# A change to a kernel

A Trainium2 kernel in raw Bass. Each change is traced through the code before it is run; then its result is given, and at the end why.

## The inputs

From the reference program:

~~~python
D_MODEL = 1024
BATCH = 1
SEQ = 1024
DEPTH = 1
CTX_LEN = 256
GRID_W = 64
N_HEADS = 16
N_KV_HEADS = 4
HEAD_DIM = 64
Q_GROUP = N_HEADS // N_KV_HEADS
WINDOW = 128
BLOCK = 128
N_FOURIER_GROUPS = 4
FOURIER_GROUP_DIM = 128
FOURIER_WIDTH = N_FOURIER_GROUPS * FOURIER_GROUP_DIM
D_FF = 2816
ROPE_BASE = 10000.0
AXIS_ROT_DIM = HEAD_DIM // 2
N_MOD = 9
RMS_EPS = 1e-6
NEG_INF = -1e30
ATTN_Q_W = N_HEADS * HEAD_DIM
ATTN_KV_W = N_KV_HEADS * HEAD_DIM
Q_OFF = 0
K_OFF = Q_OFF + ATTN_Q_W
V_OFF = K_OFF + ATTN_KV_W
U_OFF = V_OFF + ATTN_KV_W
GA_OFF = U_OFF + FOURIER_WIDTH
GF_OFF = GA_OFF + D_MODEL
D_IN = GF_OFF + D_MODEL
kernel_name = "hybrid_dit_window_gqa_fnet_macaron"
_drawn_inputs = setup_inputs
def setup_inputs(seed: int = 0) -> dict:
    key = jax.random.key(seed)
    ks = jax.random.split(key, 24)
    f32 = jnp.float32
    def dense(k, shape, fan_in, gain=1.0):
        return jax.random.normal(k, shape, f32) * (gain * fan_in ** -0.5)
    def gain_vec(k, shape):
        return 1.0 + 0.05 * jax.random.normal(k, shape, f32)
    return {
        "x": jax.random.normal(ks[0], (BATCH, SEQ, D_MODEL), f32),
        "c": jax.random.normal(ks[1], (BATCH, D_MODEL), f32),
        "ctx": jax.random.normal(ks[2], (BATCH, CTX_LEN, D_MODEL), f32),
        "c_ctx": jax.random.normal(ks[3], (D_MODEL,), f32),
        "w_ada": dense(ks[4], (DEPTH, D_MODEL, N_MOD * D_MODEL), D_MODEL, 0.5),
        "b_ada": 0.02 * jax.random.normal(ks[5], (DEPTH, N_MOD * D_MODEL), f32),
        "g_ffn1": gain_vec(ks[6], (DEPTH, D_MODEL)),
        "w_ffn1_in": dense(ks[7], (DEPTH, D_MODEL, 2 * D_FF), D_MODEL),
        "w_ffn1_out": dense(ks[8], (DEPTH, D_FF, D_MODEL), D_FF),
        "g_mix": gain_vec(ks[9], (DEPTH, D_MODEL)),
        "w_in": dense(ks[10], (DEPTH, D_MODEL, D_IN), D_MODEL),
        "attn_sink": 0.5 * jax.random.normal(ks[11], (DEPTH, N_HEADS), f32),
        "w_attn_branch": dense(ks[12], (DEPTH, ATTN_Q_W, D_MODEL), ATTN_Q_W),
        "w_fourier_branch": dense(ks[13], (DEPTH, FOURIER_WIDTH, D_MODEL), FOURIER_WIDTH),
        "w_out": dense(ks[14], (DEPTH, D_MODEL, D_MODEL), D_MODEL),
        "g_ffn2": gain_vec(ks[15], (DEPTH, D_MODEL)),
        "w_ffn2_in": dense(ks[16], (DEPTH, D_MODEL, 2 * D_FF), D_MODEL),
        "w_ffn2_out": dense(ks[17], (DEPTH, D_FF, D_MODEL), D_FF),
        "g_final": gain_vec(ks[18], (D_MODEL,)),
    }
def setup_inputs(seed=0):
    import zlib
    import numpy as np
    out = dict(_drawn_inputs(seed))
    spreads = {}
    factors = {'ctx': 4.984,
     'b_ada': 3.753,
     'g_ffn1': 7.214,
     'g_mix': 8.0,
     'attn_sink': 8.0,
     'g_ffn2': 7.734}
    for name, (base, spread) in spreads.items():
        noise = np.random.default_rng([zlib.crc32(name.encode()), seed]).standard_normal(out[name].shape)
        drawn = base * np.exp(spread * noise) if base else spread * noise
        out[name] = __import__('jax').numpy.asarray(drawn.astype(out[name].dtype))
    for name, factor in factors.items():
        out[name] = (out[name] * factor).astype(out[name].dtype)
    return out
~~~

## The kernel

This version passes the check below. Parts that the changes do not touch are left out, as marked.

~~~python
from contextlib import ExitStack
import concourse.bass as bass
from concourse import mybir
ACT = mybir.ActivationFunctionType
ALU = mybir.AluOpType
AX = mybir.AxisListType
F32 = mybir.dt.float32
R32 = mybir.dt.float32r
P = 128
D = 1024
KD = D // P
SEQ, CTX = 1024, 256
NT = 512
# ... lines 14 to 17 left out
NB = SEQ // P
NKT = (SEQ + CTX) // P
NG = 4
# ... lines 21 to 28 left out
PAN_KV = PAN_FOU + NG + NB
# ... lines 30 to 33 left out
PAN_END = PAN_FFN2 + 6 * NPAIR
FIL_FFN1 = 1
FIL_FOU = FIL_FFN1 + 36 * NPAIR
FIL_KV = FIL_FOU + (2 + NB) * NG + NB - 1 + NG
FIL_ATT = FIL_KV + 18
# ... lines 39 to 45 stand in the diff
def build(nc, T):
    with ExitStack() as ctx:
        base = 16512
        def at(name, off, shape, dt=F32):
            return nc.alloc_sbuf_tensor_at(name, shape, dt, offset=base + off)
        def sem(name):
            return ctx.enter_context(nc.semaphore(name))
        HH, HL = 0, 32768
        RING = 65536
        CON = RING + 6 * 4096
        POOL = CON + 6272
# ... lines 57 to 59 left out
        whi = [at(f"whi{s}", RING + (2 + s) * 4096, [P, D], R32) for s in range(2)]
        wlo = [at(f"wlo{s}", RING + (4 + s) * 4096, [P, D], R32) for s in range(2)]
# ... lines 62 to 65 left out
        gateT = at("gateT", c, [P, 3, KD, 2]); c += 192
# ... lines 67 to 69 left out
        ones = at("ones", c, [P, P]); c += 512
        ident = at("ident", c, [P, P]); c += 512
        identR = at("identR", c, [P, P], R32); c += 512
        mask_f = at("mask_f", c, [P, 2, P]); c += 1024
        maskR = at("maskR", c, [P, 2, P], R32); c += 1024
        altR = at("altR", c, [P, 2], R32); c += 32
        alt_f = at("alt_f", c, [P, 2]); c += 32
        sink_f = at("sink_f", c, [P, 16, 2]); c += 128
        sink_r = at("sink_r", c, [P, 16]); c += 64
        sinkH = at("sinkH", c, [P, 16, 2], R32); c += 128
        sinkL = at("sinkL", c, [P, 16, 2], R32); c += 128
        rows = at("rows", c, [NROW, P]); c += 512
        assert c <= POOL, c - POOL
        x_lat = at("x_lat", POOL, [P, KD, SEQ])
        x_ctx = at("x_ctx", POOL + 32768, [P, KD, CTX])
        Ch = at("Ch", POOL + 40960, [P, KD, CTX], R32)
        Cl = at("Cl", POOL + 49152, [P, KD, CTX], R32)
        NRM = POOL + 57344
        sq = [at(f"sq{s}", NRM + 2048 * s, [P, NT]) for s in range(2)]
# ... lines 89 to 94 stand in the diff
        rstd = [at(f"rstd{b}", GB + 32768 + 2048 * b, [P, NT]) for b in range(3)]
        x_in = at("x_in", HH, [P, NKT, D])
        ada = [at(f"ada{s}", GB + 4096 * s, [P, D]) for s in range(8)]
        adaH = whi + [at(f"adaH{s}", HL + 8192 + 4096 * s, [P, D], R32) for s in range(2)]
        adaL = wlo + [at(f"adaL{s}", HL + 16384 + 4096 * s, [P, D], R32) for s in range(2)]
        mod_row = at("mod_row", NRM, [4, D])
        condS = at("condS", NRM + 12288, [P, KD, 4], R32)
        pick = at("pick", NRM + 12544, [4, 2])
        xcH = at("xcH", POOL, [P, NG, NB, 2 * P], R32)
        xcL = at("xcL", GB + 8192, [P, NG, NB, 2 * P], R32)
        chan_f = at("chan_f", POOL + 32768, [P, 2 * P])
        chanH = at("chanH", POOL + 33792, [P, 2 * P], R32)
        chanL = at("chanL", POOL + 34816, [P, 2 * P], R32)
# ... lines 108 to 115 stand in the diff
        sinT = at("sinT", ROPE + 4096, [P, SEQ])
        swp = [at(f"swp{s}", ROPE + 8192 + 2048 * s, [P, NT]) for s in range(2)]
        rot = [at(f"rot{s}", ROPE + 12288 + 2048 * s, [P, NT]) for s in range(2)]
        kH = [at(f"kH{s}", POOL + 2048 * s, [P, NT], R32) for s in range(2)]
        kL = [at(f"kL{s}", POOL + 4096 + 2048 * s, [P, NT], R32) for s in range(2)]
        vT = [at(f"vT{s}", POOL + 8192 + 5120 * s, [P, NKT, P]) for s in range(2)]
        vS = [at(f"vS{s}", POOL + 18432 + 10240 * s, [P, 2, NKT, 2, HEAD], R32) for s in range(2)]
        o = POOL
        keyH = at("keyH", o, [P, SEQ + CTX], R32); o += 5120
        keyL = at("keyL", o, [P, SEQ + CTX], R32); o += 5120
# ... lines 126 to 154 left out
        mergedH = [Yh[:, k, :] for k in range(YK)] + [at(f"YhE{k}", POOL + 32768 + 8192 * k, [P, SEQ], R32)[:, :] for k in range(2)]
        mergedL = [Yl[:, k, :] for k in range(YK)] + [at(f"YlE{k}", POOL + 36864 + 8192 * k, [P, SEQ], R32)[:, :] for k in range(2)]
        oT = at("oT", HH, [P, KD, SEQ])
        orow = [at(f"orow{s}", HL + 4096 * s, [P, D]) for s in range(2)]
        ps = ctx.enter_context(nc.psum_tensor("ps", [P, 8, NT], F32))
        x_scr = nc.dram_tensor("x_scr", [P, KD, SEQ], F32).ap()
        f_scr = nc.dram_tensor("f_scr", [NG, 2, P, SEQ], R32).ap()
# ... lines 162 to 164 left out
        rows_in = sem("rows_in"); const_in = sem("const_in")
        x_tile_in = [sem(f"x_tile_in{t}") for t in range(NKT)]
        ones_set = sem("ones_set"); consts_set = sem("consts_set")
        cols_set = sem("cols_set"); cond_set = sem("cond_set")
        x_turned = sem("x_turned"); x_even = sem("x_even"); x_odd = sem("x_odd")
        ada_in = [sem(f"ada_in{s}") for s in range(8)]
        ada_used = sem("ada_used"); mod_set = sem("mod_set"); ada_hi = sem("ada_hi"); ada_lo = sem("ada_lo"); row_out = sem("row_out"); mod_turned = sem("mod_turned"); ident_in = sem("ident_in"); gain_set = sem("gain_set")
        panel_in = [sem(f"panel_in{s}") for s in range(2)]
        panel_hi = sem("panel_hi"); panel_split = sem("panel_split"); psum_filled = sem("psum_filled")
        def norm_sems(j):
            return {n: sem(f"n{j}_{n}") for n in ("sq", "ss", "rms", "rstd", "t", "hi", "lo")}
        def ffn_sems(j):
            return {n: sem(f"f{j}_{n}") for n in ("silu", "prod", "ghi", "glo", "acc")}
        N1, N2, N3, N4 = (norm_sems(j) for j in range(1, 5))
        F1, F2 = ffn_sems(1), ffn_sems(2)
        x_saved = sem("x_saved")
        u_hi = sem("u_hi"); u_lo = sem("u_lo"); xc_hi = sem("xc_hi"); xc_lo = sem("xc_lo")
        fb_out = sem("fb_out"); f_sum = sem("f_sum"); f_hi = sem("f_hi"); f_lo = sem("f_lo"); f_saved = sem("f_saved"); chan_in = sem("chan_in"); chan_hi = sem("chan_hi"); chan_lo = sem("chan_lo")
        rope_in = sem("rope_in"); swapped = sem("swapped"); sin_mul = sem("sin_mul"); rot_set = sem("rot_set")
        k_hi = sem("k_hi"); k_lo = sem("k_lo"); k_saved = [sem(f"k_saved{s}") for s in range(2)]
        v_out = sem("v_out"); v_hi = sem("v_hi"); v_lo = sem("v_lo"); v_saved = sem("v_saved"); cos_mul = sem("cos_mul"); a_saved = sem("a_saved")
        key_in = sem("key_in"); val_in = sem("val_in"); q_hi = sem("q_hi"); q_lo = sem("q_lo")
        qk_done = sem("qk_done"); max_set = sem("max_set"); exp_set = sem("exp_set"); rsum_set = sem("rsum_set")
        prob_set = sem("prob_set"); pt_turned = sem("pt_turned"); pt_hi = sem("pt_hi"); pt_lo = sem("pt_lo")
        pv_done = sem("pv_done"); o_low = sem("o_low"); o_out = sem("o_out")
        a_hi = sem("a_hi"); a_lo = sem("a_lo")
        fou_in = sem("fou_in"); att_in = sem("att_in"); att_in_late = sem("att_in_late"); sgf = sem("sgf"); yf = sem("yf"); sga = sem("sga"); ya = sem("ya"); ysum = sem("ysum")
        y_hi = sem("y_hi"); y_lo = sem("y_lo"); x_back = sem("x_back")
        x_res = sem("x_res")
        o_turned = sem("o_turned"); o_even = sem("o_even"); o_odd = sem("o_odd"); stored = [sem(f"stored{s}") for s in range(2)]
        CREDIT = [(panel_split, 2), (F1["silu"], 3), (F1["prod"], 3), (F1["glo"], 3), (F1["acc"], 4),
                  (F2["silu"], 2), (F2["prod"], 2), (F2["glo"], 2), (F2["acc"], 4),
# ... lines 197 to 210 left out
        def _(sp):
            sp.dma_start(rows[ROW_B:ROW_C, :], T["b_ada"].rearrange("(r n) -> r n", n=P)).then_inc(rows_in, 16)
            for r, name in ((ROW_C, "c"), (ROW_CCTX, "c_ctx"), (ROW_G1, "g_ffn1"), (ROW_GM, "g_mix"),
                            (ROW_G2, "g_ffn2"), (ROW_GF, "g_final")):
                sp.dma_start(rows[r:r + KD, :], T[name].rearrange("(r n) -> r n", n=P)).then_inc(rows_in, 16)
            sp.dma_start(ident[:, :], T["ident"]).then_inc(ident_in, 16)
            for t in range(NKT):
                src = T["x"][t * P:(t + 1) * P, :] if t < NB else T["ctx"][(t - NB) * P:(t - NB + 1) * P, :]
                sp.dma_start(x_in[:, t, :], src).then_inc(x_tile_in[t], 16)
            def ada_load(m, k):
                sp.dma_start(ada[k][:, :], T["w_ada"][k * P:(k + 1) * P, bass.ds(m, D)]).then_inc(ada_in[k], 16)
# ... lines 222 to 235 left out
            def ffn_load(j, p0):
                win, wout = chunks(w_in[j]), chunks(w_out[j])
                with sp.Fori(0, NPAIR) as i:
# ... lines 239 to 243 left out
                    for half in range(2):
                        load(half, i * 6 + (p0 + 4 + half + 1), raw[half][:, :].rearrange("p (f n) -> p f n", f=2),
                             lambda at, half=half: wout[:, bass.ds(at, 2), half * NT:(half + 1) * NT], i * 2)
            ffn_load(1, PAN_FFN1)
            win = chunks(T["w_in"])
            for g in range(NG):
                load(g % 2, PAN_FOU + g + 1, k3(raw[g % 2]), lambda at, g=g: win[:, :, U_OFF + g * P:U_OFF + (g + 1) * P], 0)
            for n in range(NB):
                load(n % 2, PAN_FOU + NG + n + 1, raw[n % 2][:, :], lambda at, n=n: T["dft_pos"][n * P:(n + 1) * P, :], 0)
# ... lines 253 to 256 left out
            def key_load(g):
                for z, part in enumerate((keyH, keyL)):
                    for h in range(2):
                        sp.dma_start(part[HEAD * h:HEAD * (h + 1), :].bitcast(F32), k_scr[z, g * HEAD:(g + 1) * HEAD, :].bitcast(F32)).then_inc(key_in, 16)
            def val_load(g):
                sp.dma_start(val[:, :, :].rearrange("p t n -> p (t n)").bitcast(F32), v_scr[:, g, :].bitcast(F32)).then_inc(val_in, 16)
            att_load(0)
            att_load(1)
            for s in range(2):
                sp.wait_ge(k_saved[s], 32 * 3)
            sp.wait_ge(v_saved, 32)
            sp.wait_ge(v_lo, 6)
            key_load(0)
            val_load(0)
            att_load(2)
            att_load(3)
            wf, wa, wo = chunks(T["w_fourier_branch"]), chunks(T["w_attn_branch"]), chunks(T["w_out"])
            def fou_gate_load(d, z=0):
                load(0, d * 2 + (PAN_MRG + 2 * z + 1), k3(raw[0]), lambda at: win[:, :, bass.ds(at, P)], d * P + (z * P + GF_OFF))
            def fou_load(d, z=0):
                load(1, d * 2 + (PAN_MRG + 2 * z + 2), raw[1][:, 0:NG * P].rearrange("p (k n) -> p k n", k=NG), lambda at: wf[:, :, bass.ds(at, P)], d * P + z * P)
            sp.wait_ge(f_saved, 32 * NG)
            sp.dma_start(fouH[:, :, :].bitcast(F32), f_scr[:, 0, :, :].rearrange("g p n -> p g n").bitcast(F32)).then_inc(fou_in, 16)
            for j in range(2 * NKV):
                if j + 4 < 2 * NKV:
                    att_load(j + 4)
                if j == 2 * NKV - 2:
                    fou_gate_load(0)
                if j == 2 * NKV - 1:
                    fou_load(0)
                    sp.wait_ge(q_lo, 8 * NKV)
                    sp.dma_start(fouL[:, :, :].bitcast(F32), f_scr[:, 1, :, :].rearrange("g p n -> p g n").bitcast(F32)).then_inc(fou_in, 16)
                if j % 2 and j + 1 < 2 * NKV:
                    sp.wait_ge(qk_done, 2 * NB * (j + 1))
                    key_load(j // 2 + 1)
                    sp.wait_ge(pv_done, 1 + NB * (j + 1))
                    val_load(j // 2 + 1)
                sp.wait_ge(a_lo, 2 * j + 2)
                for z, part in enumerate((aH, aL)):
                    sp.dma_start(a_scr[j, z, :, :].bitcast(F32), part[:, :].bitcast(F32)).then_inc(a_saved, 16)
            with sp.Fori(0, KD - 1) as d:
                fou_gate_load(d, 1)
                fou_load(d, 1)
            with sp.Fori(0, KD // 2) as i:
                for n in range(2):
                    load(n, i * 2 + (PAN_MRG + 2 * KD + n + 1), k3(raw[n]), lambda at: win[:, :, bass.ds(at, P)], i * (2 * P) + (GA_OFF + n * P))
            with sp.Fori(0, KD // 2) as i:
                for n in range(2):
                    load(n, i * 2 + (PAN_MRG + 3 * KD + n + 1), k3(raw[n]), lambda at: wa[:, :, bass.ds(at, P)], i * (2 * P) + n * P)
            with sp.Fori(0, KD // 2) as i:
# ... lines 307 to 309 left out
            for t in range(NB):
                sp.wait_ge(o_even, t + 1)
                sp.wait_ge(o_odd, t + 1)
                sp.dma_start(T["out"][t * P:(t + 1) * P, :], orow[t % 2][:, :]).then_inc(stored[t % 2], 16)
            for s in range(2):
                sp.wait_ge(stored[s], 16 * NB // 2)
        @block.tensor
        def _(pe):
            pe.wait_ge(rows_in, 7 * 16)
            pe.wait_ge(ident_in, 16)
            pe.transpose(ps[:, 6, 0:NROW], rows[:, :], ident[0:NROW, 0:NROW]).then_inc(psum_filled, 1)
            for t in range(NKT):
                pe.wait_ge(x_tile_in[t], 16)
                for half in range(2):
                    if t >= 2:
                        pe.wait_ge(x_odd if half else x_even, t - 1)
                    for k in range(4):
                        kk = half * 4 + k
                        mm = pe.transpose(ps[:, 2 * (t % 2) + half, k * P:(k + 1) * P], x_in[:, t, kk * P:(kk + 1) * P], ident[:, :])
                    mm.then_inc(x_turned, 1)
# ... lines 330 to 337 left out
            def three(out, lh, ll, rh, rl, start, stop):
                pe.matmul(out, lh, rh, start=start, stop=False)
                pe.matmul(out, lh, rl, start=False, stop=False)
                return pe.matmul(out, ll, rh, start=False, stop=stop)
            def project(bank, s, hi, lo, t0, n, nk=KD, waits={}):
                for k in range(nk):
                    rh, rl = (t[k][:, t0:t0 + n] if isinstance(t, list) else t[:, k, t0:t0 + n] for t in (hi, lo))
                    if k in waits:
                        pe.wait_ge(*waits[k])
                    mm = three(ps[:, bank, 0:n], whi[s][:, k * P:(k + 1) * P], wlo[s][:, k * P:(k + 1) * P],
                               rh, rl, k == 0, k == nk - 1)
                mm.then_inc(psum_filled, 1)
            def ffn_mm(S, blocks, p0, NS):
                nb = len(blocks)
                with pe.Fori(0, NPAIR) as i:
                    for fl in range(2):
                        for half in range(2):
                            s = 2 * fl + half
                            pe.wait_ge(panel_split, i * 6 + (2 + p0 + s + 1))
                            for b, (_, hi, lo, t0, n, _, _) in enumerate(blocks):
                                pe.wait_ge(NS["lo"], KD * (b + 1))
                                pe.wait_ge(S["prod" if half else "silu"], i * (2 * nb) + (fl * nb + b + 1))
                                if half and fl == 0:
                                    pe.wait_ge(S["acc"], i * (8 * nb) + 4)
                                project(3 * half + b, s % 2, hi, lo, t0, n)
                    for half in range(2):
                        pe.wait_ge(panel_split, i * 6 + (2 + p0 + 4 + half + 1))
                        for b, (_, _, _, _, n, _, g0) in enumerate(blocks):
# ... lines 366 to 375 stand in the diff
            pe.wait_ge(cols_set, 1)
            norm_mm(N1, ALL)
            pe.wait_ge(cond_set, 4)
            pe.wait_ge(N1["rms"], 3)
            def ada_mm(m, k):
# ... lines 381 to 383 left out
                for half in range(2):
                    w = slice(half * NT, (half + 1) * NT)
                    pe.matmul(ps[0:4, 4 + half, :], condS[:, k, :], adaH[k % 4][:, w], start=(k == 0), stop=False)
                    mm = pe.matmul(ps[0:4, 4 + half, :], condS[:, k, :], adaL[k % 4][:, w], start=False, stop=(k == KD - 1))
                mm.then_inc(ada_used, 1)
            def ada_turn(m):
                pe.wait_ge(row_out, m * 2)
                pe.wait_ge(mod_set, m)
                for d in range(KD):
                    mm = pe.matmul(ps[:, 7, 2 * d:2 * d + 2], mod_row[:, d * P:(d + 1) * P], pick[:, :],
                                   start=(d == 0), stop=True, skip_group_check=True)
                mm.then_inc(mod_turned, 1)
# ... lines 396 to 435 left out
            for n in range(NB):
                pe.wait_ge(panel_split, 2 + PAN_FOU + NG + n + 1)
                st, sp_ = n == 0, n == NB - 1
                for g in range(NG):
# ... lines 440 to 446 left out
                    for z in range(2):
                        mm = three(ps[:, 2 * g + z, :], xcH[:, g, n, z * P:(z + 1) * P], xcL[:, g, n, z * P:(z + 1) * P],
                                   whi[n % 2][:, z * NT:(z + 1) * NT], wlo[n % 2][:, z * NT:(z + 1) * NT], st, sp_)
                    if st:
                        mm = alternating()
                    if sp_ or g == NG - 1:
                        mm.then_inc(psum_filled, 1)
            for n in range(4):
                pe.wait_ge(panel_split, 2 + PAN_KV + n + 1)
                for b, (_, hi, lo, t0, m, _, _) in enumerate(ALL):
                    pe.wait_ge(N2["lo"], KD * (b + 1))
                    bank = 3 * (n % 2) + b
                    if n < 2:
                        pe.wait_ge(f_sum, bank // 2 + 1)
                    else:
                        pe.wait_ge(rot_set, 3 * (n - 2) + b + 1)
                    project(bank, n % 2, hi, lo, t0, m)
            pe.wait_ge(f_sum, NG)
            for e in range(6):
                vc, g0 = e // 3, 4 * (e % 3)
# ... lines 467 to 469 left out
                for t in range(min(4, NKT - g0)):
                    mm = pe.transpose(ps[:, 6 + e % 2, t * P:(t + 1) * P], vT[vc][:, g0 + t, :], ident[:, :])
                mm.then_inc(psum_filled, 1)
            pe.wait_ge(v_lo, 6)
            def q_part(pj, b, bank, k0, k1):
                s = pj % 2
                for k in range(k0, k1):
                    mm = three(ps[:, bank, :], whi[s][:, k * P:(k + 1) * P], wlo[s][:, k * P:(k + 1) * P],
                               Hh[:, k, b * NT:(b + 1) * NT], Hl[:, k, b * NT:(b + 1) * NT], k == 0, k == KD - 1)
                if k1 == KD:
                    mm.then_inc(psum_filled, 1)
            def scores(g, pj, b, h):
                keys = KEYS[b]
                loc = len(keys) - 2
                if h == 0:
                    pe.wait_ge(q_lo, g * 8 + (pj * 4 + (b // 4 + 1) * 2))
                pe.wait_ge(exp_set, g * (4 * NB) + ((pj * NB + b) * 2 + h + 1))
# ... lines 487 to 509 stand in the diff
                    return
                if e == 0:
                    pe.wait_ge(prob_set, g * (4 * NB) + ((pl * NB + b) * 2 + 2))
                tiles = [(t, h) for t in range(len(KEYS[b])) for h in range(2)]
                pe.wait_ge(pt_lo, g * (2 * NGROUP) + (pl * NGROUP + GROUP0[b] + e + 1))
                for z, (t, h) in enumerate(tiles[4 * e:4 * e + 4]):
                    mm = pe.matmul(ps[:, 4 + (GROUP0[b] + e) % 2, z * P:(z + 1) * P], pr[b % 2][h][:, t * P:(t + 1) * P], dg[b % 2][h][:, :],
                                   start=(z == 0), stop=True, skip_group_check=True)
                mm.then_inc(pt_turned, 1)
            def mix(g, pl, b):
                keys = KEYS[b]
# ... lines 521 to 524 left out
                for t, kt in enumerate(keys):
                    pe.matmul(ps[:, 7, 0:2 * P], val[:, kt, :], ptH[b % 2][:, t * 2 * P:(t + 1) * 2 * P], start=(t == 0), stop=False)
                    mm = pe.matmul(ps[:, 7, 0:2 * P], val[:, kt, :], ptL[b % 2][:, t * 2 * P:(t + 1) * 2 * P],
                                   start=False, stop=(t == len(keys) - 1))
                mm.then_inc(pv_done, 1)
            def pair(g, pl, last):
                fill = {0: (0, 0, 3), 1: (0, 3, 6), 2: (0, 6, 8), 4: (1, 0, 2), 5: (1, 2, 4), 6: (1, 4, 6), 7: (1, 6, 8)}
                for b in range(NB):
# ... lines 533 to 547 left out
                    if b in fill and not last:
                        half, k0, k1 = fill[b]
# ... lines 550 to 607 left out
            for t in range(NB):
                pe.wait_ge(N4["t"], KD * (t // 4 + 1))
                for half in range(2):
                    if t >= 2:
                        pe.wait_ge(o_odd if half else o_even, t - 1)
                    for k in range(4):
                        kk = half * 4 + k
                        mm = pe.transpose(ps[:, 2 * (t % 2) + half, k * P:(k + 1) * P], oT[:, kk, t * P:(t + 1) * P], ident[:, :])
                    mm.then_inc(o_turned, 1)
        @block.scalar
        def _(act):
# ... lines 619 to 647 left out
            def ffn_act(S, blocks, p0, f0, last=False):
                nb = len(blocks)
                def body(i, final=False):
                    filled = [0, nb, 2 * nb, 3 * nb, 4 * nb, 8 * nb]
                    for s in range(6):
                        if not (final and s == 5):
                            split_hi((s + 1) % 2, i * 48 + 16 * ((p0 + s + 1) // 2 + 1), i * (12 * nb) + (f0 + filled[s]))
                        fl = s // 2
                        for b, (_, _, _, _, n, _, g0) in enumerate(blocks):
                            if s in (0, 2):
                                act.wait_ge(psum_filled, i * (12 * nb) + (f0 + filled[s] + b + 1))
                                act.wait_ge(S["glo"], i * (2 * nb) + (fl * nb + b + 1))
                                act.activation(act_t[:, g0:g0 + n], ps[:, b, 0:n], ACT.Silu).then_inc(S["silu"], 1)
                            if s in (1, 3):
                                act.wait_ge(S["prod"], i * (2 * nb) + (nb + fl * nb + b + 1))
                                act.activation(gH[:, fl, g0:g0 + n], act_t[:, g0:g0 + n], ACT.Copy).then_inc(S["ghi"], 1)
# ... lines 664 to 670 left out
            def ada_split(m, k):
# ... lines 672 to 674 left out
                act.activation(adaH[k % 4][:, :], ada[k][:, :], ACT.Copy).then_inc(ada_hi, 1)
            def row_copy(m):
                act.wait_ge(ada_used, m * KD)
                act.wait_ge(mod_turned, m)
                act.activation(mod_row[:, 0:NT], ps[0:4, 4, :], ACT.Copy).then_inc(row_out, 1)
            for k in range(KD):
                ada_split(0, k)
# ... lines 682 to 688 stand in the diff
            row_copy(NMOD)
            act.wait_ge(gain_set, 1)
            norm_act(N1, ALL, 0)
            ffn_act(F1, ALL, PAN_FFN1, FIL_FFN1)
            act.wait_ge(F1["acc"], 4 + 24 * NPAIR)
# ... lines 694 to 699 left out
            def u_out(g):
                for b in range(2):
                    act.wait_ge(psum_filled, FIL_FOU + (2 + NB) * max(g - 1, 0) + 2 * (g > 0) + b + 1)
                    act.activation(uH[g % 2][:, b * NT:(b + 1) * NT], ps[:, 2 * (g % 2) + b, :], ACT.Copy).then_inc(u_hi, 1)
            def xc_out(g):
                for n in range(NB):
                    act.wait_ge(psum_filled, FIL_FOU + 4 + (2 + NB) * g - 2 * (g == NG - 1) + n + 1)
                    act.activation(xcH[:, g, n, :], ps[:, 4 + n % 4, 0:2 * P], ACT.Copy).then_inc(xc_hi, 1)
            fou_split(1, 0)
            u_out(0)
            act.wait_ge(chan_in, 16)
            act.activation(chanH[:, :], chan_f[:, :], ACT.Copy).then_inc(chan_hi, 1)
# ... lines 712 to 722 left out
            for n in range(NB - 1):
                fou_split(NG + n + 2, (2 + NB) * NG + n + 1)
            for g in range(NG):
                act.wait_ge(psum_filled, FIL_FOU + (2 + NB) * NG + NB - 1 + g + 1)
                if g > 0:
# ... lines 728 to 736 stand in the diff
                    z = 3 * n + b
                    if n < 2:
                        act.wait_ge(rot_set, z + 1)
                        if z >= 2:
                            act.wait_ge(k_saved[z % 2], 32 * (z // 2))
                        act.activation(kH[z % 2][:, 0:m], rot[z % 2][:, 0:m], ACT.Copy).then_inc(k_hi, 1)
                    else:
                        act.wait_ge(psum_filled, FIL_KV + z + 1)
                        act.activation(vT[n - 2][:, g0 // P:(g0 + m) // P, :], ps[:, 3 * (n % 2) + b, 0:m].rearrange("p (t n) -> p t n", n=P),
                                       ACT.Copy).then_inc(v_out, 1)
            for e in range(6):
                vc, g0 = e // 3, 4 * (e % 3)
                w = min(4, NKT - g0)
                act.wait_ge(psum_filled, FIL_KV + 12 + e + 1)
                act.activation(vS[vc][:, :, g0:g0 + w, 0, :], ps[:, 6 + e % 2, 0:w * P].rearrange("p (t v e) -> p v t e", v=2, e=HEAD),
                               ACT.Copy).then_inc(v_hi, 1)
# ... lines 753 to 755 left out
            def queries(g, pj, b):
                act.wait_ge(rot_set, g * 4 + (6 + 2 * pj + b + 1))
                for h in range(2):
                    r = slice(HEAD * h, HEAD * (h + 1))
                    act.activation(qS[pj % 2][h][r, b * NT:(b + 1) * NT], rot[b][r, :], ACT.Copy, scale=HEAD ** -0.5).then_inc(q_hi, 1)
# ... lines 761 to 766 left out
            def turned_hi(g, pl, b, e):
# ... lines 768 to 771 left out
                act.activation(ptH[b % 2][:, NT * e:NT * e + w], ps[:, 4 + (GROUP0[b] + e) % 2, 0:w], ACT.Copy).then_inc(pt_hi, 1)
            def low_out(g, pl, b):
                act.wait_ge(pv_done, g * (2 * NB) + (1 + pl * NB + b + 1))
                act.activation(oLow[b % 2][:, :, :], ps[HEAD:P, 7, 0:2 * P].rearrange("p (h n) -> p h n", h=2), ACT.Copy).then_inc(o_low, 1)
# ... lines 776 to 858 left out
        def _(dve):
            dve.memset(ones[:, :], 1.0).then_inc(ones_set, 1)
            dve.memset(epsT[:, :], EPS)
            dve.wait_ge(psum_filled, 1)
            dve.tensor_copy(cols[:, :], ps[:, 6, 0:NROW]).then_inc(cols_set, 1)
# ... lines 864 to 867 left out
            def split_lo(s, n):
                dve.wait_ge(panel_hi, n)
                dve.tensor_tensor(wlo[s][:, :], raw[s][:, :], whi[s][:, :].bitcast(F32), ALU.subtract).then_inc(panel_split, 1)
# ... lines 871 to 874 left out
            def norm_dve(S, blocks, j, last=False):
                for b, (x, hi, lo, t0, n, c, _) in enumerate(blocks):
                    dve.wait_ge(S["rstd"], b + 1)
                    def low(k):
                        dve.wait_ge(S["hi"], b * KD + k + 1)
                        dve.scalar_tensor_tensor(lo[:, k, t0:t0 + n], tn[k % 2][:, 0:n], modT[:, 3 * j, k, c:c + 1],
                                                 hi[:, k, t0:t0 + n].bitcast(F32), ALU.add, ALU.subtract).then_inc(S["lo"], 1)
                    for k in range(KD):
                        gain = cols[:, ROW_GF + k:ROW_GF + k + 1] if last else gainT[:, j, k, c:c + 1]
                        dst = oT[:, k, t0:t0 + n] if last else tn[k % 2][:, 0:n]
                        if not last and b * KD + k >= 2:
                            dve.wait_ge(S["lo"], b * KD + k - 1)
                        dve.scalar_tensor_tensor(dst, x[:, k, t0:t0 + n], gain, rstd[b][:, 0:n], ALU.mult, ALU.mult).then_inc(S["t"], 1)
# ... lines 888 to 891 left out
            def ffn_dve(S, blocks, p0, f0, j, last=False):
                nb = len(blocks)
                def body(i, final=False):
                    filled = [0, nb, 2 * nb, 3 * nb, 4 * nb, 8 * nb]
                    for s in range(6):
                        if not (final and s == 5):
# ... lines 898 to 917 stand in the diff
                if last:
                    body(NPAIR - 1, True)
            dve.wait_ge(cond_set, 3)
            dve.tensor_tensor(condS[:, :, 2:4], cond[:, :, :], condS[:, :, 0:2].bitcast(F32), ALU.subtract)
            dve.wait_ge(ident_in, 16)
            dve.tensor_tensor(pick[:, :], ident[0:4, 0:2], ident[0:4, 2:4], ALU.add).then_inc(cond_set, 1)
            norm_dve_rstd(N1, ALL)
            def ada_split(m, k):
                dve.wait_ge(ada_hi, m * KD + (k + 1))
                dve.tensor_tensor(adaL[k % 4][:, :], ada[k][:, :], adaH[k % 4][:, :].bitcast(F32), ALU.subtract).then_inc(ada_lo, 1)
# ... lines 928 to 931 left out
            def mod_add(m):
                dve.wait_ge(mod_turned, m + 1)
                dve.tensor_tensor(modT[:, bass.ds(m - 1, 1), :, :], ps[:, 7, 0:2 * KD].rearrange("p (a d s) -> p a d s", a=1, s=2),
                                  cols[:, bass.ds((m - 1) * KD, KD)].unsqueeze(1).unsqueeze(3).to_broadcast([P, 1, KD, 2]), ALU.add).then_inc(mod_set, 1)
            for k in range(KD):
                ada_split(0, k)
# ... lines 938 to 944 stand in the diff
            split_lo(0, 1)
            row_copy(NMOD)
            mod_add(NMOD)
            dve.wait_ge(mod_set, NMOD + 1)
            for j, r in enumerate((ROW_G1, ROW_GM, ROW_G2)):
                for s in range(2):
                    dve.scalar_tensor_tensor(gainT[:, j, :, s], modT[:, 3 * j + 1, :, s], 1.0, cols[:, r:r + KD], ALU.add, ALU.mult)
                last = dve.tensor_scalar(gateT[:, j, :, :], modT[:, 3 * j + 2, :, :], 1.0 if j == 1 else 0.5, None, ALU.mult)
# ... lines 953 to 958 left out
            dve.tensor_copy(identR[:, :], ident[:, :])
            dve.tensor_copy(maskR[:, :, :], mask_f[:, :, :])
            dve.tensor_copy(altR[:, :], alt_f[:, :]).then_inc(consts_set, 1)
            dve.memset(sink_f[:, :, 1:2], NEG)
            dve.tensor_copy(sink_f[:, :, 0], sink_r[:, :]).then_inc(cols_set, 1)
            dve.wait_ge(cols_set, 2)
# ... lines 965 to 970 stand in the diff
            norm_dve(N2, ALL, 1)
            dve.wait_ge(x_saved, 16)
            def u_low(g):
                for b in range(2):
                    dve.wait_ge(u_hi, g * 2 + b + 1)
                    w = slice(b * NT, (b + 1) * NT)
                    dve.tensor_tensor(uL[g % 2][:, w], ps[:, 2 * (g % 2) + b, :], uH[g % 2][:, w].bitcast(F32), ALU.subtract).then_inc(u_lo, 1)
            def xc_low(g):
                for n in range(NB):
                    dve.wait_ge(xc_hi, g * NB + n + 1)
                    dve.tensor_tensor(xcL[:, g, n, :], ps[:, 4 + n % 4, 0:2 * P], xcH[:, g, n, :].bitcast(F32), ALU.subtract).then_inc(xc_lo, 1)
# ... lines 982 to 985 left out
            dve.wait_ge(chan_hi, 1)
            dve.tensor_tensor(chanL[:, :], chan_f[:, :], chanH[:, :].bitcast(F32), ALU.subtract).then_inc(chan_lo, 1)
# ... lines 988 to 998 left out
            for n in range(NB - 1):
                fou_split(NG + n + 2)
            for g in range(NG):
                dve.wait_ge(fb_out, g + 1)
                if g > 0:
                    dve.wait_ge(f_lo, g)
                dve.tensor_tensor(fT[:, 1:NT], ps[:, 2 * g, 1:NT], fB[:, 1:NT], ALU.subtract)
                dve.tensor_tensor(fT[:, SEQ - 1:NT:-1], ps[:, 2 * g, 1:NT], fB[:, 1:NT], ALU.add)
# ... lines 1007 to 1013 stand in the diff
                    dve.stream_shuffle(swp[z % 2][:, 0:n], ps[:, s, 0:n], [i ^ 1 for i in range(32)]).then_inc(swapped, 1)
                    return by_cos
                return dve.tensor_copy(rot[z % 2][:, 0:n], ps[:, s, 0:n])
            dve.wait_ge(rope_in, 32)
            for n in range(4):
# ... lines 1019 to 1021 left out
                for b, (_, _, _, t0, m, _, _) in enumerate(ALL):
                    z = 3 * n + b
                    dve.wait_ge(psum_filled, FIL_KV + z + 1)
                    if z >= 2:
                        dve.wait_ge(k_lo, z - 1)
                    if b < 2:
                        rotate(3 * n + b, z, t0, m, True)
                        dve.wait_ge(cos_mul, 2 * n + b + 1)
                        dve.wait_ge(sin_mul, 2 * n + b + 1)
                        dve.tensor_tensor(rot[z % 2][:, 0:m], rot[z % 2][:, 0:m], swp[z % 2][:, 0:m], ALU.add).then_inc(rot_set, 1)
                    else:
                        rotate(3 * n + b, z, t0, m, False).then_inc(rot_set, 1)
                    dve.wait_ge(k_hi, z + 1)
                    dve.tensor_tensor(kL[z % 2][:, 0:m], rot[z % 2][:, 0:m], kH[z % 2][:, 0:m].bitcast(F32), ALU.subtract).then_inc(k_lo, 1)
            for e in range(6):
                vc, g0 = e // 3, 4 * (e % 3)
                w = min(4, NKT - g0)
                dve.wait_ge(v_hi, e + 1)
                dve.tensor_tensor(vS[vc][:, :, g0:g0 + w, 1, :], ps[:, 6 + e % 2, 0:w * P].rearrange("p (t v e) -> p v t e", v=2, e=HEAD),
                                  vS[vc][:, :, g0:g0 + w, 0, :].bitcast(F32), ALU.subtract).then_inc(v_lo, 1)
# ... lines 1042 to 1044 left out
            def q_rotate(g, pj, b, bank):
                dve.wait_ge(psum_filled, g * 4 + (FIL_ATT + 2 * pj + b + 1))
                rotate(bank, b, b * NT, NT, True)
            def q_add(g, pj, b):
                dve.wait_ge(cos_mul, g * 4 + (4 + 2 * pj + b + 1))
                dve.wait_ge(sin_mul, g * 4 + (4 + 2 * pj + b + 1))
                dve.tensor_tensor(rot[b][:, :], rot[b][:, :], swp[b][:, :], ALU.add).then_inc(rot_set, 1)
# ... lines 1052 to 1169 left out
            with dve.Fori(0, KD // 2) as i:
                for n in range(2):
                    split_lo((n + 1) % 2, i * 2 + (PAN_OUT + n + 2))
                    for b in range(2):
                        dve.wait_ge(psum_filled, i * 4 + (FIL_OUT + 2 * n + b + 1))
# ... lines 1175 to 1177 left out
                        dve.scalar_tensor_tensor(xd, ps[:, 4 + 2 * n + b, :], gt, xd, ALU.mult, ALU.add).then_inc(x_res, 1)
# ... lines 1179 to 1191 left out
        def _(pool):
            for z, (s, n) in enumerate(CREDIT):
                pool.memset(dummy[:, z:z + 1], 0.0).then_inc(s, n)
            def freed(saved, free, i, col):
                pool.wait_ge(saved, i * 32 + 32)
                pool.wait_ge(free, i + 1)
                pool.tensor_tensor(dummy[:, col:col + 1], dummy[:, 0:1], dummy[:, 0:1], ALU.add).then_inc(free, 1)
            pool.wait_ge(F1["acc"], 4 + 24 * NPAIR)
            pool.dma_start(x_scr, x_lat[:, :, :]).then_inc(x_saved, 16)
            pool.dma_start(cosT[:, :], T["rope_cos"]).then_inc(rope_in, 16)
            pool.dma_start(sinT[:, :], T["rope_sin"]).then_inc(rope_in, 16)
            pool.wait_ge(N2["lo"], 3 * KD)
            pool.dma_start(chan_f[:, :], T["dft_chan"]).then_inc(chan_in, 16)
# ... lines 1205 to 1211 stand in the diff
            for n in range(2):
                for b, (_, _, _, t0, m, _, g0) in enumerate(ALL):
                    z = 3 * n + b
                    if b < 2:
                        pool.wait_ge(swapped, 2 * n + b + 1)
                        sine(z, m, t0)
                    pool.wait_ge(k_lo, z + 1)
                    for q, part in enumerate((kH, kL)):
                        pool.dma_start(k_scr[q, n * P:(n + 1) * P, g0:g0 + m], part[z % 2][:, 0:m]).then_inc(k_saved[z % 2], 16)
# ... lines 1221 to 1230 left out
            def diagonal(g, pj, b, h):
                pool.wait_ge(rsum_set, g * (4 * NB) + ((pj * NB + b) * 2 + h + 1))
                z = slice(2 * (b % 2) + h, 2 * (b % 2) + h + 1)
                pool.tensor_tensor(dg[b % 2][h][:, :], ident[:, :], rsum[:, z].to_broadcast([P, P]), ALU.mult).then_inc(prob_set, 1)
# ... lines 1235 to 1313 left out
~~~

## The check

Each version is built for the chip and then run in the instruction-level simulator with its race detector on. The run must end, and the outputs must be finite and agree with the reference within bounds. A version can fail by a data race, a semaphore race, a deadlock, NaN or inf, wrong values, a read of memory that it has not written, or a refusal by the build. The simulator fills memory that was never written with NaN and refuses most reads of bytes that still belong to an earlier tile. The race detector takes semaphore waits and drains, with what follows from them, as order. Queue order serves between TensorE's matmuls and transposes, except in the row-tile case below; on another engine it does not order a compute instruction's write after an earlier compute instruction's read, whatever the distance. It also counts as data races, when nothing orders them, two engines on one PSUM bank and 32-partition quadrant, reads included; two matmuls from different row tiles of one tiling mode into one bank and quadrant; and two Pool instructions in which different Q7 cores both read or both write the same 16 partitions, the cores being counted from each operand's start partition. A wait on an engine's compute instruction covers its earlier compute instructions. Most reads of SBUF or PSUM bytes last written under another tensor's name are refused, padding included.

## Change 1, to the kernel above

~~~diff
--- before.py
+++ after.py
@@ -39,7 +39,7 @@
 FIL_MRG = FIL_ATT + 4 * NKV
 FIL_OUT = FIL_MRG + 8 * KD
 FIL_FFN2 = FIL_OUT + 2 * KD
-KEYS = [[k for k in (b - 1, b, b + 1) if 0 <= k < NB] + [NB, NB + 1] for b in range(NB)]
+KEYS = [[b - 1, b + 1, NB, NB + 1, b] if 0 < b < NB - 1 else sorted([b, 1 if b == 0 else b - 1]) + [NB, NB + 1] for b in range(NB)]
 GROUPS = [-(-2 * len(k) // 4) for k in KEYS]
 GROUP0 = [sum(GROUPS[:b]) for b in range(NB)]
 NGROUP = sum(GROUPS)
@@ -89,6 +89,8 @@
         tn = [at(f"tn{s}", NRM + 4096 + 2048 * s, [P, NT]) for s in range(2)]
         rms = [at(f"rms{s}", NRM + 8192 + 2048 * s, [P, NT]) for s in range(2)]
         GB = NRM + 16384
+        sinkR = at("sinkR", GB + 40960, [P, 16, 2], R32)
+        onesR = at("onesR", GB + 40960 + 128, [P, P], R32)
         gH = at("gH", GB, [P, 2, SEQ + CTX], R32)
         gL = at("gL", GB + 10240, [P, 2, SEQ + CTX], R32)
         act_t = at("act_t", GB + 20480, [P, SEQ + CTX])
@@ -108,8 +110,8 @@
         uH = [at(f"uH{s}", NRM + 8192 * s, [P, SEQ], R32) for s in range(2)]
         uL = [at(f"uL{s}", NRM + 8192 * s + 4096, [P, SEQ], R32) for s in range(2)]
         fT = at("fT", NRM, [P, SEQ])
-        fH = at("fH", NRM + 4096, [P, SEQ], R32)
-        fL = at("fL", NRM + 8192, [P, SEQ], R32)
+        fH = [at(f"fH{s}", (NRM + 4096, POOL + 32768)[s], [P, SEQ], R32) for s in range(2)]
+        fL = [at(f"fL{s}", (NRM + 8192, POOL + 36864)[s], [P, SEQ], R32) for s in range(2)]
         fB = at("fB", NRM + 12288, [P, NT])
         ROPE = GB
         cosT = at("cosT", ROPE, [P, SEQ])
@@ -366,10 +368,12 @@
                             if half == 0:
                                 pe.wait_ge(S["glo"], i * (2 * nb) + (nb + nb + b + 1))
                             for d in range(4):
+                                if half == 0 and b == 0 and d >= 2 and d - 1 < nb:
+                                    pe.wait_ge(S["prod"], i * (2 * nb) + (nb + nb + d - 1 + 1))
                                 pe.wait_ge(S["acc"], i * (8 * nb) + ((half * nb + b) * 4 + d + 1))
                                 for fl in range(2):
                                     w = slice(fl * NT + d * P, fl * NT + (d + 1) * P)
-                                    mm = three(ps[:, 4 + d, 0:n], whi[half][:, w], wlo[half][:, w],
+                                    mm = three(ps[:, 4 + (d + 2) % 4, 0:n], whi[half][:, w], wlo[half][:, w],
                                                gH[:, fl, g0:g0 + n], gL[:, fl, g0:g0 + n], fl == 0, fl == 1)
                                 mm.then_inc(psum_filled, 1)
             pe.wait_ge(ones_set, 1)
@@ -487,23 +491,27 @@
                 S = ps[:, 2 * h:2 * h + 2, :].rearrange("p a n -> p (a n)")
                 q = qS[pj % 2][h][:, b * P:(b + 1) * P]
                 k0 = keys[0] * P
-                runs = [(0, k0, loc * P)]
-                if loc == 3:
-                    runs += [(384, SEQ, P), (512, SEQ + P, P)]
+                inner = len(keys) == 5
+                def near(part):
+                    if inner:
+                        return part[:, k0:k0 + 4 * P].rearrange("p (a n) -> p a n", a=2)[:, :, 0:P]
+                    return part[:, k0:k0 + 2 * P]
+                runs = [(0, near), (2 * P, lambda part: part[:, SEQ:SEQ + 2 * P])]
+                if inner:
+                    runs += [(4 * P, lambda part: part[:, b * P:(b + 1) * P])]
+                for r0, of in runs:
+                    w = P if r0 == 4 * P else 2 * P
+                    pe.matmul(S[:, r0:r0 + w], q, of(keyH), start=(r0 % NT == 0), stop=False, skip_group_check=True)
+                    pe.matmul(S[:, r0:r0 + w], q, of(keyL), start=False, stop=True, skip_group_check=True)
+                if inner:
+                    pe.matmul(S[:, 0:2 * P], identR[:, :], maskR[:, :, :], start=False, stop=True, skip_group_check=True)
+                elif b == 0:
+                    pe.matmul(S[:, P:2 * P], identR[:, :], maskR[:, 1, :], start=False, stop=True, skip_group_check=True)
                 else:
-                    runs += [(256, SEQ, 2 * P)]
-                for r0, c0, w in runs:
-                    pe.matmul(S[:, r0:r0 + w], q, keyH[:, c0:c0 + w], start=(r0 % NT == 0), stop=False, skip_group_check=True)
-                    pe.matmul(S[:, r0:r0 + w], q, keyL[:, c0:c0 + w], start=False, stop=True, skip_group_check=True)
-                if b > 0:
                     pe.matmul(S[:, 0:P], identR[:, :], maskR[:, 0, :], start=False, stop=True, skip_group_check=True)
-                if b < NB - 1:
-                    r0 = (loc - 1) * P
-                    pe.matmul(S[:, r0:r0 + P], identR[:, :], maskR[:, 1, :], start=False, stop=True, skip_group_check=True)
                 r0 = len(keys) * P
                 hd = bass.ds(g * 4 + (2 * pj + h), 1)
-                pe.matmul(S[:, r0:r0 + 2], identR[:, :], sinkH[:, hd, :], start=(r0 % NT == 0), stop=False, skip_group_check=True)
-                pe.matmul(S[:, r0:r0 + 2], identR[:, :], sinkL[:, hd, :], start=False, stop=True,
+                pe.matmul(S[:, r0:r0 + 2], onesR[:, :], sinkR[:, hd, :], start=(r0 % NT == 0), stop=True,
                           skip_group_check=True).then_inc(qk_done, 1)
             def turn(g, pl, b, e):
                 if e >= GROUPS[b]:
@@ -682,7 +690,7 @@
             with act.Fori(1, NMOD) as m:
                 for k in range(KD):
                     ada_split(m, k)
-                    if k == 3:
+                    if k == 2:
                         row_copy(m)
             act.wait_ge(ada_used, NMOD * KD - 3)
             split_hi(0, 16, 1)
@@ -728,9 +736,9 @@
                     act.wait_ge(f_sum, g)
                 act.activation(fB[:, :], ps[:, 2 * g + 1, :], ACT.Copy).then_inc(fb_out, 1)
                 act.wait_ge(f_sum, g + 1)
-                if g > 0:
-                    act.wait_ge(f_saved, 32 * g)
-                act.activation(fH[:, :], fT[:, :], ACT.Copy).then_inc(f_hi, 1)
+                if g > 1:
+                    act.wait_ge(f_saved, 32 * (g - 1))
+                act.activation(fH[g % 2][:, :], fT[:, :], ACT.Copy).then_inc(f_hi, 1)
             for n in range(4):
                 split_hi((n + 1) % 2, 16 * ((PAN_KV + n + 1) // 2 + 1), FIL_KV + 3 * n)
                 for b, (_, _, _, _, m, _, g0) in enumerate(ALL):
@@ -898,20 +906,23 @@
                             split_lo((s + 1) % 2, i * 6 + (p0 + s + 2))
                         fl = s // 2
                         if s in (1, 3):
-                            for b, (_, _, _, _, n, _, g0) in enumerate(blocks):
-                                dve.wait_ge(psum_filled, i * (12 * nb) + (f0 + filled[s] + b + 1))
-                                dve.wait_ge(S["silu"], i * (2 * nb) + (nb + fl * nb + b + 1))
-                                dve.tensor_tensor(act_t[:, g0:g0 + n], ps[:, 3 + b, 0:n], act_t[:, g0:g0 + n], ALU.mult).then_inc(S["prod"], 1)
-                            for b, (_, _, _, _, n, _, g0) in enumerate(blocks):
-                                dve.wait_ge(S["ghi"], i * (2 * nb) + (fl * nb + b + 1))
-                                dve.tensor_tensor(gL[:, fl, g0:g0 + n], act_t[:, g0:g0 + n], gH[:, fl, g0:g0 + n].bitcast(F32),
-                                                  ALU.subtract).then_inc(S["glo"], 1)
+                            for b in range(nb + 1):
+                                if b < nb:
+                                    n, g0 = blocks[b][4], blocks[b][6]
+                                    dve.wait_ge(psum_filled, i * (12 * nb) + (f0 + filled[s] + b + 1))
+                                    dve.wait_ge(S["silu"], i * (2 * nb) + (nb + fl * nb + b + 1))
+                                    dve.tensor_tensor(act_t[:, g0:g0 + n], ps[:, 3 + b, 0:n], act_t[:, g0:g0 + n], ALU.mult).then_inc(S["prod"], 1)
+                                if b > 0:
+                                    n, g0 = blocks[b - 1][4], blocks[b - 1][6]
+                                    dve.wait_ge(S["ghi"], i * (2 * nb) + (fl * nb + b))
+                                    dve.tensor_tensor(gL[:, fl, g0:g0 + n], act_t[:, g0:g0 + n], gH[:, fl, g0:g0 + n].bitcast(F32),
+                                                      ALU.subtract).then_inc(S["glo"], 1)
                         if s >= 4:
                             for b, (x, _, _, t0, n, c, _) in enumerate(blocks):
                                 for d in range(4):
                                     k = (s - 4) * 4 + d
                                     dve.wait_ge(psum_filled, i * (12 * nb) + (f0 + filled[s] + 4 * b + d + 1))
-                                    dve.scalar_tensor_tensor(x[:, k, t0:t0 + n], ps[:, 4 + d, 0:n], gateT[:, j, k, c:c + 1],
+                                    dve.scalar_tensor_tensor(x[:, k, t0:t0 + n], ps[:, 4 + (d + 2) % 4, 0:n], gateT[:, j, k, c:c + 1],
                                                              x[:, k, t0:t0 + n], ALU.mult, ALU.add).then_inc(S["acc"], 1)
                 with dve.Fori(0, NPAIR - last) as i:
                     body(i)
@@ -938,7 +949,7 @@
             with dve.Fori(1, NMOD) as m:
                 for k in range(KD):
                     ada_split(m, k)
-                    if k == 3:
+                    if k == 2:
                         row_copy(m)
                     if k == 6:
                         mod_add(m)
@@ -965,6 +976,11 @@
             dve.tensor_copy(sinkH[:, :, :], sink_f[:, :, :]).then_inc(cols_set, 1)
             dve.wait_ge(cols_set, 3)
             dve.tensor_tensor(sinkL[:, :, :], sink_f[:, :, :], sinkH[:, :, :].bitcast(F32), ALU.subtract).then_inc(cols_set, 1)
+            dve.tensor_copy(onesR[:, :], ones[:, :])
+            dve.wait_ge(cols_set, 4)
+            dve.tensor_scalar(sink_f[:, :, :], sinkH[:, :, :].bitcast(F32), ident[:, 0:1], None, ALU.mult).then_inc(cols_set, 1)
+            dve.wait_ge(cols_set, 5)
+            dve.scalar_tensor_tensor(sinkR[:, :, :], sinkL[:, :, :].bitcast(F32), ident[:, 1:2], sink_f[:, :, :], ALU.mult, ALU.add).then_inc(cols_set, 1)
             ffn_dve(F1, ALL, PAN_FFN1, FIL_FFN1, 0)
             dve.wait_ge(F1["acc"], 4 + 24 * NPAIR)
             norm_dve_rstd(N2, ALL)
@@ -1007,7 +1023,7 @@
                 dve.tensor_copy(fT[:, NT:NT + 1], fB[:, 0:1])
                 dve.tensor_copy(fT[:, 0:1], ps[:, 2 * g, 0:1]).then_inc(f_sum, 1)
                 dve.wait_ge(f_hi, g + 1)
-                dve.tensor_tensor(fL[:, :], fT[:, :], fH[:, :].bitcast(F32), ALU.subtract).then_inc(f_lo, 1)
+                dve.tensor_tensor(fL[g % 2][:, :], fT[:, :], fH[g % 2][:, :].bitcast(F32), ALU.subtract).then_inc(f_lo, 1)
             def rotate(s, z, t0, n, lat):
                 if lat:
                     by_cos = dve.tensor_tensor(rot[z % 2][:, 0:n], ps[:, s, 0:n], cosT[:, t0:t0 + n], ALU.mult).then_inc(cos_mul, 1)
@@ -1205,7 +1221,7 @@
             for g in range(NG):
                 pool.wait_ge(f_lo, g + 1)
                 for z, part in enumerate((fH, fL)):
-                    pool.dma_start(f_scr[g, z, :, :], part[:, :]).then_inc(f_saved, 16)
+                    pool.dma_start(f_scr[g, z, :, :], part[g % 2][:, :]).then_inc(f_saved, 16)
             def sine(z, n, t0):
                 pool.tensor_tensor(swp[z % 2][:, 0:n], swp[z % 2][:, 0:n], sinT[:, t0:t0 + n], ALU.mult).then_inc(sin_mul, 1)
             pool.wait_ge(rope_in, 32)
~~~

### Trace

1. Hunks in order.
 - `KEYS`: inner blocks become `[b-1, b+1, 8, 9, b]`.
 - New `sinkR`, `onesR` at `GB + 40960`.
 - `fH`, `fL` become pairs; slot 1 sits at `POOL + 32768` and `POOL + 36864`.
 - PE down projection: bank `4 + (d + 2) % 4`, new `prod` waits.
 - `scores`: merged runs, one mask matmul, one sink matmul.
 - Act `row_copy` at k == 2.
 - Act `fH[g % 2]`, with `f_saved` waits one trip laxer.
 - DVE: `prod` and `glo` interleaved, same bank rotation.
 - DVE `row_copy` at k == 2.
 - DVE builds `onesR` and `sinkR`, `cols_set` up to 6.
 - DVE `fL[g % 2]`.
 - Pool saves `part[g % 2]`.

2. `KEYS` and scores. For b = 3, `k0` = 256, and `part[:, 256:768]` split in two with `0:P` kept gives columns 256..383 and 512..639, blocks 2 and 4. At b = 6 the slice ends at 640 + 512 = 1152, inside 1280. The context lands at 256..511 and block b at 512..639, which matches the key order that `mix` walks through `val[:, kt, :]`. b = 0 gives [0, 1, 8, 9] with mask 1 on the second block; b = 7 gives [6, 7, 8, 9] with mask 0 on the first. Inner masks 0 and 1 fall on b-1 and b+1.

3. Written bits in scores. `start` is set at r0 = 0 and at r0 = 512. The run at 256 has start False over bits cleared by the r0 = 0 matmul, so it overwrites, and its `keyL` matmul adds. The inner sink at 640 likewise finds cleared bits in the second bank; at the edges it sits at 512 with start True. No earlier group in either bank is cleared midway.

4. Does the sink keep its value? `sinkR` is `sinkL * ident[:, 1:2] + sinkH * ident[:, 0:1]`: partition 0 holds the high part, partition 1 the low part, the rest zero. Ones transposed times that gives high + low in every row, as before. `sink_f` is overwritten after `cols_set` 4, which covers its last reader, and `sinkR` waits for 5. PE reads it much later, behind `q_lo`, a low-part count reached after this DVE code.

5. Space. `GB + 40960` = 96384 + 57344 + 16384 + 40960 = 211072; plus 640 plus base 16512 is 228224, against 224 KiB = 229376. It fits by 1152 bytes. `xcL` starts at `GB + 8192` and is 32768 bytes, so it ends exactly at `GB + 40960`; `rstd` ends at `GB + 38912`. Part of the attention layout is left out, so an overlap there cannot be tested.

6. FFN banks, nb = 3. Up projections use banks 3, 4, 5; down uses 6, 7, 4, 5 for d = 0..3. Is bank 4 still being read by `prod` b = 1? With credit 3, the `prod` of fl = 1, b = 1 brings the count to 6i + 8; the wait at d = 2 is 6i + 3 + 3 + 1 + 1 = 6i + 8. At d = 3 it is 6i + 9, for b = 2 and bank 5. With nb = 2 and credit 2, d = 2 waits for 4i + 6, the fl = 1, b = 1 product, and bank 5 has no up projection. In the next pair the up projection waits `acc` at `i * (8 * nb) + 4`, all earlier sums. Reuse of each bank by the same d stays behind its `acc` wait.

7. DVE interleave. The order is prod0, prod1, glo0, prod2, glo1, glo2. glo0 needs `ghi` 0, which needs only prod0. `silu` for fl = 1, b = 0 needs glo0 of fl = 0, which needs prod1 and thus `silu` b = 1 of fl = 0, earlier on Act. There is no cycle. `ghi` waits become `fl * nb + b` with b already one higher, the same number.

8. `row_copy` at k == 2. It needs `ada_used` at 8m (the previous row's matmuls), and `mod_turned` at m. Since `mod_add(m)` waits for m + 1 at k == 6, the count m was already reached in trip m - 1. Splits 0..2 of the new row do not feed that condition, so the earlier position adds no cycle. The PE body of this loop is partly left out.

9. The f pair, inside its own loop. Pool saves slot g % 2 with two DMAs, 32 per g. Act at g = 2 waits for `f_saved` 32, at g = 3 for 64. Two saves in flight share a semaphore, so is 64 at g = 3 exact? Saves for g = 0, 1, 2 may all be issued: Pool issues g = 2 once `f_lo` is 3, and DVE writes that after `f_hi` 3. At Act's wait in trip 3, `f_sum` has reached 4, so save 2 may already be in flight. Its increments can help the count to 64 while part of save 1, which reads `fH[1]`, has not landed. The Trainium skill's page on DMA says exactly this of two DMAs sharing a semaphore, and that completion is not in issue order. The same holds at g = 2: the wait for 32 can be met by increments of save 1 in place of save 0, as save 1 is issued at `f_lo` 2. The old wait of 32g came with at most g saves issued, so it asked for all of them; that exactness is lost.

10. What does the loose wait expose? At g = 2 Act writes `fH[0]` while save 0 may still be reading it. Nothing else printed waits for the save before this write: DVE's `fL[g % 2]` write follows `f_hi` only, and `f_sum` does not involve Pool. So the write is not ordered after the DMA's read, and the wait can be met by different increments.

11. Slot 1 against later tenants. `vS[1]` starts at `POOL + 18432 + 10240` = POOL + 28672 and runs 10240 bytes to POOL + 38912. `fH[1]` is POOL + 32768..36864 and `fL[1]` is 36864..40960, so both overlap. At e = 3, Act writes `vS[1][:, 1, 0, 0, :]` at offset 5120, POOL + 33792, inside `fH[1]`. Save g = 3 reads slot 1. Act's highest `f_saved` wait is now 64 of 128, and its e loop waits only for `psum_filled`. `k_saved` waits concern other DMAs on the Pool queue, whose completion says nothing about save 3. SP's `f_saved` wait of 32 * NG comes after its `v_lo` wait of 6, too late. This write is unordered with the DMA's read as well.

12. `chan_f`, `chanH` and `chanL` lie under `fH[1]`. Their readers precede the `psum_filled` counts behind `f_sum` 2, so that reuse is ordered.

13. Forecast. Bank rotation, scores and sink hold. The f double buffer leaves two openings: the `f_saved` waits of 32 and 64 that mixed increments can meet, reached first at g = 2, and the `vS[1]` write over save 3's source, with no wait at all. The first is met earlier, in either guise: a detector may name the ambiguous wait (semaphore race) or the `fH[0]` overwrite (data race). The issue-time condition depends on Pool's progress, but a happens-before detector does not need it. The memory overlap of step 11 is certain on every schedule, so a data race is the more robust naming, with a semaphore race close behind.

Verdict before the run: it fails with a data race (chance of passing: 4 in 100).

### Result

The version failed with a semaphore race.

~~~text
SemaphoreRace: Activation (I-5985) waits for semaphore $187 f_saved >= 32, which can be met by Pool (I-9364) (incremented it to 16), Pool (I-9365) (incremented it to 32) and also by Pool (I-9367) (incremented it to 48), Pool (I-9368) (incremented it to 64): on hardware the wait may pass after either.
~~~

## Trying a fix

Step 9: Activation's `f_saved` wait of 32 at g = 2 is I-5985; Pool's I-9364 and I-9365 are save 0, I-9367 and I-9368 save 1. Pool must order each save after its predecessor's increments, without another semaphore. Step 11's `vS[1]` overwrite needs 128.

~~~diff
--- before.py
+++ after.py
@@ -757,4 +757,6 @@
                 w = min(4, NKT - g0)
                 act.wait_ge(psum_filled, FIL_KV + 12 + e + 1)
+                if e == 3:
+                    act.wait_ge(f_saved, 32 * NG)
                 act.activation(vS[vc][:, :, g0:g0 + w, 0, :], ps[:, 6 + e % 2, 0:w * P].rearrange("p (t v e) -> p v t e", v=2, e=HEAD),
                                ACT.Copy).then_inc(v_hi, 1)
@@ -1221,4 +1223,6 @@
             for g in range(NG):
                 pool.wait_ge(f_lo, g + 1)
+                if g > 0:
+                    pool.wait_ge(f_saved, 32 * g)
                 for z, part in enumerate((fH, fL)):
                     pool.dma_start(f_scr[g, z, :, :], part[g % 2][:, :]).then_inc(f_saved, 16)
~~~

Save g's increments now follow all 32g earlier ones, so Activation's waits for 32 and 64 are exact, and the second slot still lets a save overlap the next split. At e = 3 the count 128 covers save 3 before `vS[1]` is written, and DVE's low write follows `v_hi`. All four saves are issued before Pool's K work, so no cycle appears. Remaining risk lies in left-out tenants of the new tensors and in the other hunks. Chance of passing: 84 in 100.

The patched version passed the check.

The patched version passed and was not run on a chip. Pool's wait cures the miscount, but the patch over-orders: each save now waits until the one before has landed. "Pool must order each save" is too strong: a semaphore per slot would also do, and save 3 already follows Act's wait for 64 through `f_hi` and `f_lo`. "`vS[1]` overwrite needs 128" is unproven: the `k_saved` waits of 64 already follow save 3's reads. The other hunks passed only together.

## Why change 1 failed

Among DMA increments on one semaphore, one that a wait for at least a count did not count is safe only if it is ordered after that wait or after the increments it counted. Before the change, save g could not be issued until Act's wait for `32 * g` had passed. After it, no `f_saved` wait stands before save 1, so its increments are ordered neither after Act's wait for 32 nor after those of save 0. A chip could be harmed (not run). The Trainium skill's DMA page says that each of 16 engines posts +1. Eight engines finishing four DMAs give 32 while eight others still read `fH[0]`.

The trace in hindsight. Steps 9 and 10 reached the cause. Step 13 then chose the wrong kind of fault, although it had itself placed the g = 2 wait before any `vS[1]` write.

Step 11 overreached with "whose completion says nothing about save 3". Within one queue of one engine, a later packet's write comes after an earlier packet's read. The k saves follow save 3 on Pool, and the full count takes in all 16 engines. Act passes `act.wait_ge(k_saved[z % 2], 32 * (z // 2))` up to z = 5 before the `vS` writes, and save 3 only reads slot 1. So step 11's "unordered with the DMA's read as well" and step 13's "with no wait at all" are false too. The patched version waits for 128 there as well, so its pass does not show whether the checker uses this order.

To carry over. When a buffer becomes a pair and its release wait is relaxed by one trip, check whether the next slot's DMAs can increment the same semaphore. If their increments are ordered neither after the wait nor after the increments that it counts, the count does not identify the slot. When weighing an overwrite of a DMA's source, separate "finished reading" from "landed" before calling later completions on the same queue worthless.
